# A change to a kernel

A Trainium2 kernel in raw Bass. Each change is traced through the code before it is run; then its result is given, and at the end why.

## The inputs

From the reference program:

~~~python
D_MODEL = 1024
BATCH = 1
SEQ = 1024
DEPTH = 2
DEC_BATCH = 8
DEC_SEQ = 16
PAST_LEN = 256
CHUNK = 64
N_A_LAYERS = DEPTH // 2
N_B_LAYERS = DEPTH - N_A_LAYERS
EPS = 1e-6
GLA_HEADS = 4
GLA_DK = D_MODEL // 2 // GLA_HEADS
GLA_DV = D_MODEL // GLA_HEADS
GLA_GATE_RANK = 16
GLA_TAU = 16.0
GLA_BLOCK = 64
GLA_IN = 2 * GLA_HEADS * GLA_DK + 2 * GLA_HEADS * GLA_DV + GLA_GATE_RANK
ATT_HEADS = 16
ATT_DH = D_MODEL // ATT_HEADS
N_PAST_CHUNKS = 8
BAND_PAST = N_PAST_CHUNKS * CHUNK
BAND = BAND_PAST + CHUNK
REL_CLIP = 128
NEG_INF = -1e30
D_FF = -(-8 * D_MODEL // (3 * 256)) * 256
kernel_name = "yoco_gla_chunkband_stream_step"
_drawn_inputs = setup_inputs
def setup_inputs(seed: int = 0) -> dict:
    key = jax.random.key(seed)
    ks = jax.random.split(key, 24)
    f32 = jnp.float32
    win = min(BAND_PAST, PAST_LEN)
    nrm = lambda k, shape, s: jax.random.normal(k, shape, f32) * s
    return {
        "x_prompt": nrm(ks[0], (BATCH, SEQ, D_MODEL), 1.0),
        "x_sample": nrm(ks[1], (DEC_BATCH, DEC_SEQ, D_MODEL), 1.0),
        "state_gla": nrm(ks[2], (N_A_LAYERS, DEC_BATCH, GLA_HEADS, GLA_DK, GLA_DV), 1.0),
        "cache_k": nrm(ks[3], (DEC_BATCH, win, ATT_HEADS, ATT_DH), 1.0),
        "cache_v": nrm(ks[4], (DEC_BATCH, win, ATT_HEADS, ATT_DH), 1.0),
        "norm_mix": 1.0 + nrm(ks[5], (DEPTH, D_MODEL), 0.02),
        "norm_ffn": 1.0 + nrm(ks[6], (DEPTH, D_MODEL), 0.02),
        "norm_final": 1.0 + nrm(ks[7], (D_MODEL,), 0.02),
        "gla_w_in": nrm(ks[8], (N_A_LAYERS, D_MODEL, GLA_IN), D_MODEL ** -0.5),
        "gla_w_gate2": nrm(ks[9], (N_A_LAYERS, GLA_GATE_RANK, GLA_HEADS * GLA_DK), GLA_GATE_RANK ** -0.5),
        "gla_b_gate": nrm(ks[10], (N_A_LAYERS, GLA_HEADS * GLA_DK), 0.1),
        "gla_norm": 1.0 + nrm(ks[11], (N_A_LAYERS, GLA_HEADS * GLA_DV), 0.02),
        "gla_w_out": nrm(ks[12], (N_A_LAYERS, GLA_HEADS * GLA_DV, D_MODEL), (GLA_HEADS * GLA_DV) ** -0.5),
        "kv_norm": 1.0 + nrm(ks[13], (D_MODEL,), 0.02),
        "w_kv": nrm(ks[14], (D_MODEL, 2 * ATT_HEADS * ATT_DH), D_MODEL ** -0.5),
        "attn_w_q": nrm(ks[15], (N_B_LAYERS, D_MODEL, ATT_HEADS * ATT_DH), D_MODEL ** -0.5),
        "attn_rel_bias": nrm(ks[16], (N_B_LAYERS, ATT_HEADS, 2 * REL_CLIP + 1), 0.5),
        "attn_w_out": nrm(ks[17], (N_B_LAYERS, ATT_HEADS * ATT_DH, D_MODEL), (ATT_HEADS * ATT_DH) ** -0.5),
        "ffn_w_gate": nrm(ks[18], (DEPTH, D_MODEL, D_FF), D_MODEL ** -0.5),
        "ffn_w_up": nrm(ks[19], (DEPTH, D_MODEL, D_FF), D_MODEL ** -0.5),
        "ffn_w_down": nrm(ks[20], (DEPTH, D_FF, D_MODEL), D_FF ** -0.5),
    }
def setup_inputs(seed=0):
    import zlib
    import numpy as np
    out = dict(_drawn_inputs(seed))
    spreads = {}
    factors = {'norm_ffn': 2.968, 'norm_final': 8.212, 'gla_norm': 4.575, 'kv_norm': 7.534}
    for name, (base, spread) in spreads.items():
        noise = np.random.default_rng([zlib.crc32(name.encode()), seed]).standard_normal(out[name].shape)
        drawn = base * np.exp(spread * noise) if base else spread * noise
        out[name] = __import__('jax').numpy.asarray(drawn.astype(out[name].dtype))
    for name, factor in factors.items():
        out[name] = (out[name] * factor).astype(out[name].dtype)
    return out
~~~

## The kernel

This version passes the check below. Parts that the changes do not touch are left out, as marked.

~~~python
from contextlib import ExitStack, contextmanager
import concourse.bass as bass
from concourse import mybir
F32 = mybir.dt.float32
F32R = mybir.dt.float32r
I32 = mybir.dt.int32
ALU = mybir.AluOpType
ACT = mybir.ActivationFunctionType
P = 128
D = 1024
DK = D // P
SEQ = 1024
DEC_B, DEC_S = 8, 16
DEC = DEC_B * DEC_S
TOK = SEQ + DEC
NT = TOK // P
GRP = 384
# ... lines 18 to 23 stand in the diff
PAIRS = HEADS // 2
PAST = 256
CHUNK = 64
# ... lines 27 to 32 left out
HALF = TOK // 2
GS, AHEAD = 3, 2
O_PARTS = [(h, slice(c * (DK // 2), (c + 1) * (DK // 2)), slice(g * (HALF // 2), (g + 1) * (HALF // 2)))
# ... lines 36 to 39 left out
def operands(nc, S, ctx, tag):
    S.x_hi = ctx.enter_context(nc.sbuf_tensor(f"{tag}_x_hi", [P, DK, TOK], F32R))
    S.x_lo = ctx.enter_context(nc.sbuf_tensor(f"{tag}_x_lo", [P, DK, TOK], F32R))
def f32(ap):
    return ap.bitcast(F32)
@contextmanager
def semaphores(nc):
    made = []
    def sem(name):
        made.append(nc.alloc_semaphore(name))
        return made[-1]
    yield sem
# ... lines 52 to 57 left out
def begin(nc, S, a):
    with semaphores(nc) as sem:
        made, strip_in, strip_made, strip_kept = (
            sem(n) for n in ("consts_made", "strip_in", "strip_made", "strip_kept"))
        x_in = [sem(f"x_in{i}") for i in range(NT)]
# ... lines 63 to 68 stand in the diff
            strip = ctx.enter_context(nc.sbuf_tensor("bias_strip", [HEADS, STRIP], F32))
            xt = ctx.enter_context(nc.sbuf_tensor("x_rows", [P, NT, D], F32))
            ps = ctx.enter_context(nc.psum_tensor("x_ps", [P, 2, D], F32))
            block = ctx.enter_context(nc.Block())
            rows = [a["x_prompt"][0, i * P:(i + 1) * P, :] for i in range(NT - 1)]
# ... lines 74 to 80 stand in the diff
                    sp.dma_start(xt[:, i, :], rows[i]).then_inc(x_in[i], 16)
                    if i == 0:
                        sp.dma_start(S.gains[:, G_MIX0, :], a["norm_mix"][0].rearrange("(k p) -> p k", p=P),
                                     allow_slow_non_contiguous=True).then_inc(gain_in, 16)
                        sp.dma_start(table[:], a["attn_rel_bias"][0]).then_inc(strip_in, 16)
                    if i == 3:
                        sp.dma_start(a_raw.rearrange("p (k n) -> p k n", n=RANK), w_in[:, :, GLA_IN - RANK:]).then_inc(a_in, 16)
# ... lines 88 to 101 left out
            def _(act):
                act.wait_ge(gain_in, 16)
                for t in range(2):
                    act.wait_ge(taken, NG * (t + 1))
                    for k in range(DK):
                        cols = slice(t * GRP, (t + 1) * GRP)
                        m = act.activation(S.mix_x_hi[:, k, cols], S.res[:, k, cols], ACT.Copy,
                                           scale=S.gains[:, G_MIX0, k:k + 1])
# ... lines 110 to 116 stand in the diff
                for i in range(NT):
                    dve.wait_ge(turned, i + 1)
                    dve.tensor_copy(S.res[:, :, i * P:(i + 1) * P],
                                    ps[:, i % 2, :].rearrange("p (k t) -> p k t", t=P)).then_inc(taken, 1)
                    if i == 1:
                        dve.wait_ge(strip_in, 16)
                        dve.tensor_scalar(strip[:, STRIP_C:], table[:, ::-1], -1.0, None, ALU.mult).then_inc(strip_made, 1)
                        dve.tensor_scalar(strip[:, :STRIP_C], table[:, 2 * CLIP:].to_broadcast([HEADS, STRIP_C]), -1.0,
                                          None, ALU.mult).then_inc(strip_made, 1)
            @block.gpsimd
            def _(pool):
# ... lines 128 to 153 left out
                step(pool.memset(S.stream[:], 1.0))
                step(pool.affine_select(S.stream[:], S.stream[:], [[-DEC_S, DEC_B]], ALU.is_ge, 0.0, base=0,
# ... lines 156 to 163 stand in the diff
    def __init__(self, nc, S, sem, ctx, tag, gain, sums, spread, final=False, acc=None):
        self.S, self.gain, self.sums, self.spread, self.final = S, gain, sums, spread, final
        self.squared, self.paired, self.added = sem(f"{tag}_squared"), sem(f"{tag}_paired"), sem(f"{tag}_added")
        self.summed, self.rooted, self.inverse = sem(f"{tag}_summed"), sem(f"{tag}_rooted"), sem(f"{tag}_inverse")
        self.diagonal, self.spread_out = sem(f"{tag}_diagonal"), sem(f"{tag}_spread")
        self.normed, self.rounded = sem(f"{tag}_normed"), sem(f"{tag}_rounded")
        self.low = [sem(f"{tag}_low{i}") for i in range(2)]
        self.work = ctx.enter_context(nc.sbuf_tensor(f"{tag}_work", [P, self.BUFS, GRP], F32))
        self.acc = ctx.enter_context(nc.sbuf_tensor(f"{tag}_acc", [P, NG, GRP], F32)) if acc is None else acc
        self.rms = ctx.enter_context(nc.sbuf_tensor(f"{tag}_rms", [P, NT], F32))
    def chunk(self, tensor, c):
        t, k = divmod(c, DK)
        return tensor[:, k, t * GRP:(t + 1) * GRP]
# ... lines 177 to 182 left out
    def squares(self, act):
        for q in range(NG * DK // 2):
# ... lines 185 to 187 left out
            act.activation(self.work[:, q % 2 * 2:q % 2 * 2 + 2, :], self.S.res[:, 2 * i:2 * i + 2, t * GRP:(t + 1) * GRP],
                           ACT.Square).then_inc(self.squared, 1)
    def root(self, act):
        act.wait_ge(self.summed, NG)
        act.activation(self.rms[:], self.sums[:, :NT], ACT.Sqrt, bias=self.S.eps[:], scale=1.0 / D).then_inc(self.rooted, 1)
    def round(self, act):
        for c in range(NG * DK):
            act.wait_ge(self.normed, c + 1)
            act.copy(self.chunk(self.S.x_hi, c), self.work[:, c % self.BUFS, :]).then_inc(self.rounded, 1)
# ... lines 197 to 199 left out
    def sum_all(self, pe):
        for t in range(NG):
            pe.wait_ge(self.added, (t + 1) * DK // 2)
            for i in range(NG):
                tile = t * NG + i
                m = pe.matmul(self.sums[:, tile:tile + 1], self.acc[:, t, i * P:(i + 1) * P], self.S.ones[:, :1])
            m.then_inc(self.summed, 1)
    def spread_all(self, pe):
        for t in range(NG):
            pe.wait_ge(self.diagonal, t + 1)
            pe.matmul(self.spread[t], self.S.ones[:], self.acc[:, t, :]).then_inc(self.spread_out, 1)
# ... lines 211 to 213 left out
    def statistics(self, dve):
        for q in range(NG * DK // 2):
            t, i = divmod(q, DK // 2)
            a, b = self.work[:, q % 2 * 2, :], self.work[:, q % 2 * 2 + 1, :]
            dve.wait_ge(self.squared, q + 1)
            if i == 0:
                dve.tensor_tensor(self.acc[:, t, :], a, b, ALU.add).then_inc(self.added, 1)
# ... lines 221 to 224 left out
            dve.tensor_tensor(self.acc[:, t, :], self.acc[:, t, :], a, ALU.add).then_inc(self.added, 1)
# ... lines 226 to 228 left out
        for t in range(NG):
            dve.tensor_tensor(self.acc[:, t, :].rearrange("p (i c) -> p i c", c=P),
                              self.S.ident[:].unsqueeze(1).to_broadcast([P, NG, P]),
                              self.rms[:, t * NG:(t + 1) * NG].unsqueeze(2).to_broadcast([P, NG, P]),
                              ALU.mult).then_inc(self.diagonal, 1)
    def normalise(self, dve):
        for c in range(NG * DK + 2):
            if c < NG * DK:
# ... lines 237 to 239 left out
                if not self.final and c >= self.BUFS:
                    by, done = self.splitter(c - self.BUFS)
                    dve.wait_ge(self.low[by], done + 1)
                x = self.chunk(self.S.res, c)
                out = x if self.final else self.work[:, c % self.BUFS, :]
                if self.gain is None:
                    dve.tensor_tensor(out, x, self.spread[t], ALU.mult).then_inc(self.normed, 1)
                else:
                    dve.scalar_tensor_tensor(out, x, self.S.gains[:, self.gain, k:k + 1], self.spread[t], ALU.mult,
                                             ALU.mult).then_inc(self.normed, 1)
            if c >= 2 and not self.final and self.splitter(c - 2)[0] == 0:
                self.split(dve, c - 2)
    def split(self, engine, c):
        engine.wait_ge(self.rounded, c + 1)
        engine.tensor_tensor(self.chunk(self.S.x_lo, c), self.work[:, c % self.BUFS, :], f32(self.chunk(self.S.x_hi, c)),
                             ALU.subtract).then_inc(self.low[self.splitter(c)[0]], 1)
# ... lines 256 to 259 left out
    def ready(self, pe, t):
# ... lines 261 to 263 left out
        for by in range(2):
            pe.wait_ge(self.low[by], sum(self.splitter(c)[0] == by for c in range((t + 1) * DK)))
class LateNorm(Norm):
    def __init__(self, nc, S, sem, ctx, tag, gain, sums, spread, acc=None):
        super().__init__(nc, S, sem, ctx, tag, gain, sums, [spread[t % len(spread)] for t in range(NG)], acc=acc)
        self.places = len(spread)
        self.kept = sem(f"{tag}_kept")
# ... lines 271 to 282 left out
    def split(self, dve, t):
        for c in range(t * DK, (t + 1) * DK):
# ... lines 285 to 291 left out
            m.then_inc(self.low[0], 1)
    def keep(self, act):
        for t in range(NG):
            act.wait_ge(self.spread_out, t + 1)
            act.copy(self.work[:, t, :], self.spread[t]).then_inc(self.kept, 1)
    def spread_all(self, pe):
        for t in range(NG):
# ... lines 299 to 301 left out
            pe.matmul(self.spread[t], self.S.ones[:], self.acc[:, t, :]).then_inc(self.spread_out, 1)
    def ready(self, pe, t):
        pe.wait_ge(self.low[0], (t + 1) * DK)
class FirstNorm(LateNorm):
    def split(self, dve, t):
        for c in range(t * DK, (t + 1) * DK):
# ... lines 308 to 311 left out
            dve.scalar_tensor_tensor(lo, x, self.S.gains[:, self.gain, k:k + 1], f32(hi), ALU.mult, ALU.subtract
                                     ).then_inc(self.low[0], 1)
    def ready(self, pe, t, k=DK - 1):
        pe.wait_ge(self.low[0], t * DK + k + 1)
class PreparedNorm(LateNorm):
    def round_last(self, act):
        for t in range(NG):
            c = t * DK + DK - 1
            act.copy(self.chunk(self.S.x_hi, c), self.chunk(self.S.res, c)).then_inc(self.rounded, 1)
    def square_last(self, act, place):
        act.activation(place, self.S.res[:, DK - 1, :], ACT.Square).then_inc(self.squared, 1)
    def split(self, dve, t):
        for c in range(t * DK, (t + 1) * DK):
# ... lines 325 to 327 left out
            dve.tensor_tensor(lo, x, f32(hi), ALU.subtract).then_inc(self.low[0], 1)
    def gather_last(self, dve, place):
        total = self.acc[:].rearrange("p t g -> p (t g)")
        dve.wait_ge(self.squared, 1)
        dve.tensor_tensor(total, total, place, ALU.add).then_inc(self.added, 1)
# ... lines 333 to 338 left out
    def invert(self, dve):
# ... lines 340 to 342 left out
        for t in range(NG):
            dve.tensor_tensor(self.acc[:, t, :].rearrange("p (i c) -> p i c", c=P),
                              self.S.ident[:].unsqueeze(1).to_broadcast([P, NG, P]),
                              self.rms[:, t * NG:(t + 1) * NG].unsqueeze(2).to_broadcast([P, NG, P]),
                              ALU.mult).then_inc(self.diagonal, 1)
    def ready(self, pe, t, k):
        pe.wait_ge(self.low[0], t * DK + k + 1)
def keep_strips(sp, S, quarter):
    h = slice(quarter * HEADS // 4, (quarter + 1) * HEADS // 4)
    sp.dma_start(S.strips[h], S.strip_rows[h].unsqueeze(1).to_broadcast([HEADS // 4, P, STRIP])).then_inc(S.strips_kept, 16)
# ... lines 353 to 360 left out
def fetch_out_operands(sp, dst, S, n):
    h, k, cols = O_PARTS[n]
    return sp.dma_start(dst[h][:, k, cols], S.o_rows.rearrange("(k p) t -> p k t", p=P)[
        :, k, h * HALF + cols.start:h * HALF + cols.stop])
def ffn(nc, S, tag, w_out, gain, w_gate, w_up, w_down, y_rows=None, first_weights=(), under_way=()):
    NB = 288
# ... lines 367 to 381 left out
    TOKEN_PARTS = [slice(0, 512), slice(512, 1024), slice(1024, TOK)] if y_rows else THIRDS
# ... lines 383 to 399 left out
    SEQ = [(i, n, b) for i in range(FT) for n, b in schedule(i)] + DOWN
# ... lines 401 to 424 left out
    with semaphores(nc) as sem:
        def s(name):
            return sem(f"{tag}_{name}")
# ... lines 428 to 454 left out
        with ExitStack() as ctx:
            x_sum = S.ahead
            x_lo = ctx.enter_context(nc.sbuf_tensor(f"{tag}_x_lo", [P, 2, 7, KH, NB], F32R))
            with nc.sbuf_tensor(f"{tag}_w_whole", [P, R_OUT, 512], F32) as w_sum:
# ... lines 459 to 493 left out
            def bank(*x):
                if len(x) == 2:
                    cols = tokens_of(*x)
# ... lines 497 to 734 left out
            def _(pe):
# ... lines 736 to 751 left out
                def sum_out(n):
# ... lines 753 to 761 left out
                    cols = slice(g * NB, (g + 1) * NB)
# ... lines 763 to 850 left out
            def _(act):
# ... lines 852 to 882 left out
                def round_o(n):
                    h, k, cols = O_PARTS[n]
# ... lines 885 to 1007 left out
                def y_scale(t, m):
                    act.wait_ge(added, ADDED[len(UNITS) - DK + m, t])
                    x = S.res[:, m, TOKEN_PARTS[t]]
                    width = TOKEN_PARTS[t].stop - TOKEN_PARTS[t].start
# ... lines 1012 to 1046 left out
            def _(dve):
# ... lines 1048 to 1055 left out
                def difference(b, o, x, y, after=None):
                    if after:
                        dve.wait_ge(x_made, STEPS[b, after])
                    dve.tensor_tensor(x_place(2, b, o), x_place(2, b, x), x_place(2, b, y), ALU.subtract).then_inc(x_made, 1)
                def low(b, o):
                    dve.wait_ge(x_rounded, ROUNDS[b, o])
                    dve.wait_ge(x_made, STEPS[b, READ_BY[o]])
                    dve.tensor_tensor(x_place(1, b, o), x_place(2, b, o), f32(x_place(0, b, o)),
                                      ALU.subtract).then_inc(x_made, 1)
# ... lines 1065 to 1112 left out
                def hidden(i, b, h):
# ... lines 1114 to 1116 left out
                    dve.tensor_tensor(g, g, sets[b][:, P1 if h else U, :], ALU.mult).then_inc(hid_done[b], 1)
                def low_o(n):
                    h, k, cols = O_PARTS[n]
                    dve.wait_ge(o_rounded, n + 1)
                    dve.tensor_tensor(o_lo[h][:, k, cols], o_raw[h][:, k, cols], f32(o_hi[h][:, k, cols]),
                                      ALU.subtract).then_inc(o_low, 1)
# ... lines 1123 to 1223 left out
                def y_gather(t, m):
# ... lines 1225 to 1228 left out
                    width = TOKEN_PARTS[t].stop - TOKEN_PARTS[t].start
                    dve.wait_ge(y_gathered, t * DK + m)
                    total = y_sums[t % 2][:, :width]
                    dve.tensor_tensor(total, total, y_squares[m % 2][:, :width], ALU.add).then_inc(y_gathered, 1)
# ... lines 1233 to 1236 left out
                def y_take(i):
# ... lines 1238 to 1242 left out
                    dve.tensor_scalar(yt[i % 3], y_turn[1], y_rms[:, i:i + 1], None, ALU.mult).then_inc(y_taken[1], 1)
# ... lines 1244 to 1264 left out
def mixer(nc, S, a, tag):
# ... lines 1266 to 1268 left out
    VW = GLA_DV
    VT = VW // P
    BLK = GLA_BLOCK
    NB = SEQ // BLK
# ... lines 1273 to 1305 left out
        kind, h, _ = x
# ... lines 1307 to 1338 left out
    with semaphores(nc) as sem:
        def s_(name):
            return sem(f"{tag}_{name}")
        spilled, small_in, gains_in = s_("res_kept"), s_("small_in"), s_("gains_in")
        loaded = [s_(f"w_loaded{i}") for i in range(ST)]
        w_rounded, w_split = s_("w_rounded"), s_("w_split")
        filled = s_("sums_filled")
        done = {"a": s_("a_done"), "k": s_("kq_done"), "v": s_("v_done"), "g": s_("g_done")}
        done["q"] = done["k"]
        turn_filled = s_("turn_filled")
        taken = [s_(f"turn_taken{i}") for i in range(2)]
        softplus, decay, grown, scaled, lasts = (s_(n) for n in ("softplus", "decay", "grown", "scaled", "lasts"))
# ... lines 1351 to 1356 stand in the diff
        rooted, inverse, gated = s_("rooted"), s_("inverse"), s_("gated")
        m_ready = s_("mixed_ready")
        m_sent, st_in, st_out = S.mixed_sent, s_("state_in"), S.states_out
        with ExitStack() as ctx:
            def sb(name, shape, dt=F32):
                return ctx.enter_context(nc.sbuf_tensor(f"{tag}_{name}", shape, dt))
            def pb(name, shape):
                return ctx.enter_context(nc.psum_tensor(f"{tag}_{name}", shape, F32))
            sb("front", [P, 2 * DK * TOK + 6 * D])
            S.x_hi, S.x_lo, stage, w_hi, w_lo = S.mix_x_hi, S.mix_x_lo, S.mix_stage, S.mix_w_hi, S.mix_w_lo
            wv_hi, wv_lo = sb("wv_hi", [P, 2, D], F32R), sb("wv_lo", [P, 2, D], F32R)
            flat = S.res[:].rearrange("p k t -> p (k t)")
            v = flat[:, :2 * TOK].rearrange("p (i d) -> p i d", d=VW)
            gate = flat[:, 2 * TOK:4 * TOK].rearrange("p (i d) -> p i d", d=VW)
# ... lines 1371 to 1378 stand in the diff
            soft, least, ln, b_sum = (sb(n, [P, GRP]) for n in ("soft", "least", "ln", "b"))
            eb = sb("eb", [P, 2, GRP])
            last = sb("eb_last", [P, 2, NB + DEC_B])
# ... lines 1382 to 1387 left out
            st = sb("state", [P, STATES, VW])
            st_fin = sb("state_last", [P, VW])
            sc = sb("scores", [P, 3, P])
# ... lines 1391 to 1396 stand in the diff
            ups = pb("update_ps", [P, 2, 512])
            tps = pb("turn_ps", [P, 2, 512])
            stream_banks = (sps[:], ops[:], ups[:, 0, :], ups[:, 1, :])
            norm = FirstNorm(nc, S, sem, ctx, f"{tag}_norm", G_MIX0, tps[:, 0, :], [tps[:, 1, :GRP]], acc)
# ... lines 1401 to 1404 left out
            def width(x):
                return VW if x[0] in "vg" else GRP
# ... lines 1407 to 1413 stand in the diff
                engine.wait_ge(taken[FILL[x] % 2], FILL[x] // 2 + 1)
            def weights(x):
# ... lines 1416 to 1422 stand in the diff
                return stage[:, UNIT[x] % ST, :DK * RANK if x[0] == "a" else D]
            def block_tokens(i):
# ... lines 1425 to 1430 left out
            def _(sp):
                fetched = [MADE]
                def fetch(x):
# ... lines 1434 to 1439 left out
                    if kind in "vg":
                        col = 2 * NQK + (NV if kind == "g" else 0) + h * VW
                        src = w_in[:, 4 * half:4 * half + 4, col:col + VW]
                    elif kind == "a":
                        src = w_in[:, :, GLA_IN - RANK:]
                    else:
                        col = (NQK if kind == "k" else 0) + h * P
# ... lines 1447 to 1456 left out
                def send_streams(h, part):
                    sp.wait_ge(stepped, h * (NB + DEC_B) + NB + part.stop)
                    sp.dma_start(a["state_gla_sample"][0, part, h, :, :].rearrange("b k v -> k b v"), st_s[:, part]
# ... lines 1460 to 1466 stand in the diff
                             ).then_inc(small_in, 16)
                sp.dma_start(S.res_rows, S.res[:]).then_inc(spilled, 16)
# ... lines 1469 to 1510 left out
            def _(pool):
                def split_unit_(x):
# ... lines 1513 to 1515 left out
                    pool.tensor_tensor(lo, staged(x), f32(hi), ALU.subtract).then_inc(w_split, 1)
                def make_k2(n):
                    h, i = at_slot(n)
                    t = i // NG
                    pool.wait_ge(done["k"], COUNT["k", h, t])
# ... lines 1521 to 1524 left out
                    pool.tensor_tensor(k2[:, n % 2, :].rearrange("p (n t) -> p n t", t=length),
                                       kq[:, 0, i * P:(i + 1) * P].rearrange("p (n t) -> p n t", t=length),
                                       last[:, h % 2, first:first + blocks].unsqueeze(2).to_broadcast([P, blocks, length]),
                                       ALU.mult).then_inc(k2_made, 1)
                def spread_queries(h):
                    pool.wait_ge(done["k"], COUNT["q", h, NG - 1])
# ... lines 1531 to 1537 left out
                def spread_values(h):
                    pool.wait_ge(done["v"], COUNT["v", h, SAMPLE])
                    if h:
                        pool.wait_ge(u_filled, h * NT)
# ... lines 1542 to 1547 stand in the diff
                pool.wait_ge(parity_made, 1)
                pool.tensor_tensor(parity[:], parities[:, 0], parities[:, 1], ALU.add).then_inc(parity_made, 1)
                pool.wait_ge(parity_made, 2)
# ... lines 1551 to 1564 left out
            def _(pe):
                def piece(x, first, last_):
                    kind, h, t = x
                    n = PLACE[x]
                    if first == 0:
# ... lines 1570 to 1574 left out
                        if old is not None:
                            pe.wait_ge(done[ITEMS[old][0]], COUNT[ITEMS[old]])
                    dst = sums_bank(x)
                    for k in range(first, last_):
                        if kind in "vg":
                            cols, w = slice(t * P, (t + 1) * P), slice(k % 4 * VW, (k % 4 + 1) * VW)
                            m = product(pe, dst, S.x_hi[:, k, cols], S.x_lo[:, k, cols], wv_hi[:, k // 4, w],
                                        wv_lo[:, k // 4, w], k == 0, k == DK - 1)
# ... lines 1583 to 1589 stand in the diff
                                        k == 0, k == DK - 1)
                    if last_ == DK:
                        m.then_inc(filled, 1)
# ... lines 1593 to 1595 left out
                        pe.wait_ge(taken[n % 2], n // 2)
                    return tps[:, n % 2, :]
                def fill(x):
# ... lines 1599 to 1605 stand in the diff
                    elif kind == "k":
                        pe.wait_ge(k2_made, n + 1)
                        m = pe.transpose(bank(x)[:, :P], k2[:, n % 2, :], S.ident[:])
                    else:
                        pe.wait_ge(gated, n + 1)
                        dst = bank(x)
                        for j in range(VT):
                            m = pe.transpose(dst[:, j * P:(j + 1) * P], og[:, n % 3, j * P:(j + 1) * P], S.ident[:])
                    m.then_inc(turn_filled, 1)
                def scores(s):
                    h, i = at_slot(s)
                    pe.wait_ge(done["q"], COUNT["q", h, i // NG])
# ... lines 1618 to 1621 left out
                    else:
                        for x in BEGIN[2:HELD]:
                            pe.wait_ge(done[x[0]], COUNT[x])
                    cols = slice(i * P, (i + 1) * P)
                    pe.matmul(sps[:, :P], kq[:, 0, cols], kq[:, 1, cols]).then_inc(s_filled, 1)
                def update(s):
                    h, i = at_slot(s)
                    is_taken(pe, ("k", s))
                    if i == 0:
                        pe.wait_ge(done["v"], COUNT["v", h, NT - 1])
# ... lines 1632 to 1711 left out
            def _(act):
                def round_weights(x):
# ... lines 1714 to 1717 left out
                    act.copy(weights(x)[0], staged(x)).then_inc(w_rounded, 1)
                def take_v(x):
# ... lines 1720 to 1724 left out
                    act.activation(v[:, i, :], sums_bank(x), ACT.Copy, scale=norm.rms[:, i:i + 1]).then_inc(done["v"], 1)
                def take_gate(x):
# ... lines 1727 to 1730 left out
                    act.activation(gate[:, i, :], sums_bank(x), ACT.Silu, scale=norm.rms[:, i:i + 1]).then_inc(done["g"], 1)
# ... lines 1732 to 1744 left out
                def take(x):
# ... lines 1746 to 1748 left out
                    if kind == "l":
# ... lines 1750 to 1752 left out
                        act.activation(soft[:], src[:, :GRP], ACT.Identity, bias=bg[:, h:h + 1]).then_inc(softplus, 1)
                        act.activation(ln[:], src[:, :GRP], ACT.Abs, bias=bg[:, h:h + 1]).then_inc(signal, 1)
                    elif kind == "k":
                        if n >= 2:
                            act.wait_ge(u_filled, n - 1)
                        act.copy(k2t[:, n % 2, :], src[:, :P]).then_inc(signal, 1)
# ... lines 1759 to 1773 left out
                def grow(n):
                    act.wait_ge(decay, 3 * n + 3)
                    if n:
                        act.wait_ge(done["q"], COUNT["q", (n - 1) // NG, (n - 1) % NG])
# ... lines 1778 to 1785 left out
                norm.keep(act)
                act.wait_ge(norm.inverse, 1)
# ... lines 1788 to 1794 stand in the diff
                    round_weights(x)
                for t in range(NG):
                    take(("l", t))
# ... lines 1798 to 1827 left out
                    take(("o", (H - 1) * NT + i))
                    send_mixed(act, (H - 1) * NT + i)
            @block.vector
# ... lines 1831 to 1839 stand in the diff
                    if n:
                        dve.wait_ge(decay, 3 * n)
                    dve.tensor_scalar(least[:], soft[:], 0.0, None, ALU.min).then_inc(decay, 1)
                    dve.wait_ge(softplus, 3 * n + 3)
                    dve.wait_ge(decay, 3 * n + 1)
                    dve.tensor_tensor(least[:], least[:], ln[:], ALU.subtract).then_inc(decay, 1)
                    dve.wait_ge(decay, 3 * n + 2)
                    if n:
                        dve.wait_ge(grown, 2 * n)
                    dve.tensor_tensor_scan(b_sum[:], reset[:, t // 2, :], least[:], 0.0, ALU.mult, ALU.add
                                           ).then_inc(decay, 1)
                def scales(n):
# ... lines 1852 to 1863 left out
                    for c in range(2):
                        dve.tensor_tensor(eb[:, c, :], eb[:, c, :], norm.work[:, t, :], ALU.mult).then_inc(scaled, 1)
                def take_kq(x):
# ... lines 1867 to 1879 left out
                    dst = kq[:, 1 if kind == "q" else 0, t * GRP:(t + 1) * GRP]
                    if kind == "q":
                        m = dve.scalar_tensor_tensor(dst, sums_bank(x), GLA_DK ** -0.5, eb[:, 0, :], ALU.mult, ALU.mult)
                    else:
                        m = dve.tensor_tensor(dst, sums_bank(x), eb[:, 1, :], ALU.mult)
                    m.then_inc(done["k"], 1)
# ... lines 1886 to 1892 left out
                def step(s):
                    h, i = at_slot(s)
                    dve.wait_ge(u_filled, s + 1)
                    for c in range(2):
# ... lines 1897 to 1909 left out
                        else:
                            m = dve.scalar_tensor_tensor(dst, st[:, n % STATES, :], last[:, h % 2, n:n + 1], src,
                                                         ALU.mult, ALU.add)
                        m.then_inc(stepped, 1)
                def step_stream(h, n):
                    dve.wait_ge(u_filled, (h + 1) * NT)
                    dve.wait_ge(o_filled, (h + 1) * NT)
                    dve.scalar_tensor_tensor(st_s[:, n, :], st_s[:, n, :], last[:, h % 2, NB + n:NB + n + 1],
                                             stream_banks[n // 2][:, n % 2 * VW:(n % 2 + 1) * VW],
                                             ALU.mult, ALU.add).then_inc(stepped, 1)
# ... lines 1920 to 1925 left out
                def gate_out(n):
                    h, i = at_slot(n)
                    last_head = h == H - 1
                    if i % NG == 0 if last_head else i == 0:
# ... lines 1930 to 1933 left out
                        dve.wait_ge(done["g"], COUNT["g", h, part.stop - 1])
                    if n >= 3:
                        dve.wait_ge(turn_filled, FILL["o", n - 3] + 1)
                    dve.scalar_tensor_tensor(og[:, n % 3, :], o[:, i, :], rms[:, i:i + 1], gate[:, i, :], ALU.mult,
                                             ALU.mult).then_inc(gated, 1)
# ... lines 1939 to 1946 left out
                for t in range(1, NG):
                    norm.split(dve, t)
# ... lines 1949 to 1954 stand in the diff
                    decays(t)
                    scales(t)
# ... lines 1957 to 1983 left out
def attention(nc, S, a, tag):
# ... lines 1985 to 1994 left out
    VW = 2 * P
# ... lines 1996 to 1999 left out
    def width(j):
        return P * min(j + 1, BAND_T) if j < PROMPT else SW
    def parts(j):
        w = width(j)
# ... lines 2004 to 2051 left out
        kind, n, _ = x
# ... lines 2053 to 2072 left out
    with semaphores(nc) as sem:
        spilled = sem("att_res_kept")
        loaded = [sem(f"att_w_loaded{i}") for i in range(ST)]
        w_scaled, w_rounded, w_split = sem("att_w_scaled"), sem("att_w_rounded"), sem("att_w_split")
        filled = sem("att_sums_filled")
        qk_done, v_done = sem("att_qk_done"), sem("att_v_done")
        bias_in, bias_s_in, masked, masked_s = (sem(f"att_{n}") for n in ("bias_in", "bias_s_in", "masked", "masked_s"))
        kc_in, vc_in = sem("att_kcache_in"), sem("att_vcache_in")
        qz_done = sem("att_qz")
        s_filled, biased = sem("att_scores_filled"), sem("att_biased")
        exped, inverse, scaled = sem("att_exp"), sem("att_inverse"), sem("att_probs")
        turn_filled = sem("att_turn_filled")
        taken = [sem(f"att_turn_taken{i}") for i in range(2)]
        o_ready = sem("att_o_ready")
        o_sent = S.turned_sent
        rows_ready, rows_sent = sem("att_rows_ready"), sem("att_rows_sent")
        v_sent = [sem(f"att_v_sent{i}") for i in range(2)]
        with ExitStack() as ctx:
            def sb(name, shape, dt=F32):
                return ctx.enter_context(nc.sbuf_tensor(f"att_{name}", shape, dt))
            def pb(name, shape):
                return ctx.enter_context(nc.psum_tensor(f"att_{name}", shape, F32))
# ... lines 2095 to 2117 left out
            norm = PreparedNorm(nc, S, sem, ctx, f"{tag}_norm", None, tps[:, 0, :], [tps[:, 1, :GRP], tps[:, 0, :GRP]], squares)
# ... lines 2119 to 2121 left out
            def sums_bank(n, w):
                if n < 4:
                    return sps[:, n // 2, n % 2 * 512:n % 2 * 512 + w]
                return gps[:, n % 2, :w]
# ... lines 2126 to 2132 left out
            def _(sp):
# ... lines 2134 to 2182 left out
                def keep_rows(stream):
                    for nm in "kv":
                        old, new = (a[n].rearrange("b s h d -> b (s h d)")[stream:stream + 1]
                                    for n in (f"cache_{nm}", f"cache_{nm}_sample"))
                        sp.dma_start(new[:, :(PAST - DEC_S) * D], old[:, DEC_S * D:]).then_inc(S.caches_kept, 16)
# ... lines 2188 to 2319 left out
            def _(pe):
                def piece(x, first, last):
# ... lines 2322 to 2333 left out
                    if kind == "v":
                        dst, cols = sums_bank(at, VW), slice(t * P, (t + 1) * P)
# ... lines 2336 to 2339 left out
                    else:
                        dst, cols, slot = sums_bank(at, GRP), slice(t * GRP, (t + 1) * GRP), "kq".index(kind)
# ... lines 2342 to 2589 left out
            def _(dve):
                def take_qk(x):
                    kind, p, t = x
                    cols = slice(t * GRP, (t + 1) * GRP)
# ... lines 2594 to 2657 left out
def build(nc, a):
    with ExitStack() as ctx:
        def sb(name, shape, dt=F32):
            return ctx.enter_context(nc.sbuf_tensor(name, shape, dt))
        def dram(name, shape):
            return nc.dram_tensor(name, shape, F32, kind="Internal").ap()
        S = Shared()
        with nc.sbuf_tensor("spare_below", [P, 2 * TOK], F32), nc.sbuf_tensor("spare", [P, 2, 2, 512], F32R) as S.spare:
            pass
        S.res = sb("res", [P, DK, TOK])
        S.ident, S.ones, S.eps = sb("ident", [P, P]), sb("ones", [P, P]), sb("eps", [P, 1])
        S.causal, S.stream, S.own_mask = sb("causal", [P, 2, P]), sb("stream", [P, DEC_B]), sb("own_mask", [P, 2, P])
        S.gains = sb("gains", [P, 6, DK])
        with nc.sbuf_tensor("first_operands", [P, 2, 7, DK // 2, HALF // 2], F32) as S.ahead:
            pass
        with ExitStack() as front:
            def first(name, shape, dt=F32):
                return front.enter_context(nc.sbuf_tensor(f"mix_{name}", shape, dt))
# ... lines 2676 to 2678 left out
        with ExitStack() as front:
            def early(name, shape, dt=F32):
                return front.enter_context(nc.sbuf_tensor(f"att_{name}", shape, dt))
# ... lines 2682 to 2686 left out
        S.o_rows = dram("o_rows", [D, TOK])
        S.res_rows = dram("res_rows", [P, DK, TOK])
        S.hid_rows = dram("hid_rows", [D_FF // P, P, TOK])
        S.strip_rows = dram("strip_rows", [HEADS, STRIP])
        S.strips = dram("strips", [HEADS, P, STRIP])
        S.caches_kept, S.strips_kept = nc.alloc_semaphore("caches_kept"), nc.alloc_semaphore("strips_kept")
        S.ahead_go, S.ahead_o = ([nc.alloc_semaphore(f"{n}{i}") for i in range(AHEAD)] for n in ("ahead_go", "ahead_o"))
        S.mixed_sent = [nc.alloc_semaphore(f"mixed_sent{i}") for i in range(3)]
        S.states_out = nc.alloc_semaphore("states_out")
        S.turned_sent = [nc.alloc_semaphore(f"turned_sent{i}") for i in range(3)]
# ... lines 2697 to 2727 left out
~~~

## The check

Each version is built for the chip and then run in the instruction-level simulator with its race detector on. The run must end, and the outputs must be finite and agree with the reference within bounds. A version can fail by a data race, a semaphore race, a deadlock, NaN or inf, wrong values, a read of memory that it has not written, or a refusal by the build. The simulator fills memory that was never written with NaN and refuses most reads of bytes that still belong to an earlier tile.

## Change 1, to the kernel above

~~~diff
--- before.py
+++ after.py
@@ -18,6 +18,7 @@
 NG = TOK // GRP
 EPS = 1e-6
 GLA_H, GLA_DK, GLA_DV, GLA_BLOCK, GLA_TAU, RANK = 4, 128, 256, 64, 16.0, 16
+STACK = 96
 NQK, NV = GLA_H * GLA_DK, GLA_H * GLA_DV
 GLA_IN = 2 * NQK + 2 * NV + RANK
 HEADS, DH = 16, 64
@@ -63,6 +64,7 @@
         turned, taken = sem("x_turned"), sem("x_taken")
         gain_in, a_in = sem("first_gain_in"), sem("a_w_in")
         rounded, a_rounded, a_split = sem("x_rounded"), sem("a_w_rounded"), sem("a_w_split")
+        a_cleared = sem("a_w_cleared")
         with ExitStack() as ctx:
             ctx.enter_context(nc.sbuf_tensor("begin_front", [P, 2 * DK * TOK + 6 * D], F32))
             table = ctx.enter_context(nc.sbuf_tensor("bias_table", [HEADS, 2 * CLIP + 1], F32))
@@ -74,7 +76,10 @@
             rows.append(a["x_sample"].rearrange("b s d -> (b s) d"))
             IDENT = 2
             w_in = a["gla_w_in"][0].rearrange("(k p) n -> p k n", p=P)
-            a_raw, a_hi, a_lo = (S.mix_stage[:, 0, :DK * RANK], S.mix_w_hi[:, 0, :DK * RANK], S.mix_w_lo[:, 0, :DK * RANK])
+            a_raw = S.mix_stage[:, 0, :DK * RANK]
+            a_hi, a_lo = (w[:, 0, :DK * STACK].rearrange("p (k c n) -> p k c n", k=DK, c=STACK // RANK)
+                          for w in (S.mix_w_hi, S.mix_w_lo))
+            a_thrice = a_raw.rearrange("p (k n) -> p k n", n=RANK).unsqueeze(2).to_broadcast([P, DK, 3, RANK])
             @block.sync
             def _(sp):
                 for i in range(NT):
@@ -110,7 +115,8 @@
                     m.then_inc(rounded, 1)
                     if t == 0:
                         act.wait_ge(a_in, 16)
-                        act.copy(a_hi, a_raw).then_inc(a_rounded, 1)
+                        act.wait_ge(a_cleared, 2)
+                        act.copy(a_hi[:, :, ::2], a_thrice).then_inc(a_rounded, 1)
                 act.wait_ge(rounded, 2)
             @block.vector
             def _(dve):
@@ -156,8 +162,11 @@
                                         channel_multiplier=1))
                 step(pool.affine_select(S.stream[:], S.stream[:], [[DEC_S, DEC_B]], ALU.is_ge, 0.0,
                                         base=DEC_S - 1, channel_multiplier=-1))
+                for x in (a_hi, a_lo):
+                    pool.memset(x[:, :, 1::2].bitcast(F32), 0.0).then_inc(a_cleared, 1)
+                pool.wait_ge(a_cleared, 2)
                 pool.wait_ge(a_rounded, 1)
-                pool.tensor_tensor(a_lo, a_raw, f32(a_hi), ALU.subtract).then_inc(a_split, 1)
+                pool.tensor_tensor(a_lo[:, :, ::2], a_thrice, f32(a_hi[:, :, ::2]), ALU.subtract).then_inc(a_split, 1)
                 pool.wait_ge(a_split, 1)
 class Norm:
     BUFS = 4
@@ -1351,6 +1360,7 @@
         prepared = s_("prepared")
         k2_made, spread_made, qz_made = s_("k2_made"), s_("spread_made"), s_("qz_made")
         parity_made = s_("parity_made")
+        w2_cleared, w2_in, w2_made, rank_made = s_("w2_cleared"), s_("w2_in"), s_("w2_made"), s_("rank_made")
         s_filled, masked = s_("scores_filled"), s_("masked")
         u_filled, stepped = s_("update_filled"), s_("stepped")
         o_filled, o_kept, squared = s_("out_filled"), s_("out_kept"), s_("squared")
@@ -1371,8 +1381,8 @@
             o = flat[:, 4 * TOK:6 * TOK].rearrange("p (i d) -> p i d", d=VW)
             kq = flat[:, 6 * TOK:].rearrange("p (n t) -> p n t", t=TOK)
             acc = sb("squares", [P, NG, GRP])
-            rank = acc[:RANK].rearrange("p n t -> p (n t)")
-            w2 = sb("w_gate2", [RANK, NQK])
+            rank = sb("rank", [STACK, TOK], F32R)
+            w2 = sb("w_gate2", [STACK, NQK], F32R)
             bg = sb("b_gate", [P, H])
             ng = sb("norm_gain", [P, H * VT])
             reset = sb("reset", [P, 2, GRP])
@@ -1391,6 +1401,7 @@
             sq = sb("square", [P, VW])
             ss, rms = sb("sums", [P, NT]), sb("rms", [P, NT])
             og = sb("out_gated", [P, 3, VW])
+            w2_raw = og[:STACK].rearrange("p n d -> p (n d)")[:, :NQK]
             mix = sb("mixed", [P, 3, VT, P])
             gps = pb("sums_ps", [P, 2, 512])
             sps, ops = pb("score_ps", [P, 512]), pb("out_ps", [P, 512])
@@ -1407,7 +1418,7 @@
             def sums_bank(x):
                 n = PLACE[x]
                 place = (gps[:, 0], gps[:, 1], sps[:], ops[:], ups[:, 0], ups[:, 1])[n] if n < HELD else gps[:, n % 2]
-                return place[:RANK if x[0] == "a" else P, :width(x)]
+                return place[:STACK if x[0] == "a" else P, :width(x)]
             def turn_bank(x):
                 return tps[:, FILL[x] % 2, :]
             def is_taken(engine, x):
@@ -1416,7 +1427,7 @@
                 kind, _, half = x
                 if kind in "vg":
                     return wv_hi[:, half, :], wv_lo[:, half, :]
-                n = (DK * RANK) if kind == "a" else D
+                n = (DK * STACK) if kind == "a" else D
                 slot = 1 if kind == "q" else 0
                 return w_hi[:, slot, :n], w_lo[:, slot, :n]
             def staged(x):
@@ -1460,7 +1471,9 @@
                                  ).then_inc(st_out, 16)
                 for x in UNITS[MADE:MADE + ST]:
                     fetch(x)
-                sp.dma_start(w2[:], a["gla_w_gate2"][0]).then_inc(small_in, 16)
+                sp.wait_ge(w2_cleared, 1)
+                for n in range(3):
+                    sp.dma_start(w2_raw[2 * n * RANK:(2 * n + 1) * RANK], a["gla_w_gate2"][0]).then_inc(w2_in, 16)
                 sp.dma_start(bg[:], a["gla_b_gate"].rearrange("l (h p) -> p (l h)", p=P), allow_slow_non_contiguous=True
                              ).then_inc(small_in, 16)
                 sp.dma_start(ng[:], a["gla_norm"].rearrange("l (n p) -> p (l n)", p=P), allow_slow_non_contiguous=True
@@ -1542,6 +1555,7 @@
                     for c in range(2):
                         pool.tensor_tensor(vs[:, c, :], v[:, SAMPLE, :], parity[:, c:c + 1].to_broadcast([P, VW]),
                                            ALU.mult).then_inc(spread_made, 1)
+                pool.memset(w2_raw, 0.0).then_inc(w2_cleared, 1)
                 pool.memset(qz[:], 0.0).then_inc(qz_made, 1)
                 pairs = S.stream[:].rearrange("p (a c) -> p a c", c=2)
                 pool.tensor_tensor(parities[:], pairs[:, :2], pairs[:, 2:], ALU.add).then_inc(parity_made, 1)
@@ -1583,7 +1597,7 @@
                         else:
                             if kind == "a":
                                 norm.ready(pe, t, k)
-                            wide = RANK if kind == "a" else P
+                            wide = STACK if kind == "a" else P
                             cols, w = slice(t * GRP, (t + 1) * GRP), slice(k * wide, (k + 1) * wide)
                             hi, lo = weights((kind, h, 0))
                             m = product(pe, dst, hi[:, w], lo[:, w], S.x_hi[:, k, cols], S.x_lo[:, k, cols],
@@ -1599,7 +1613,7 @@
                     kind, n = x
                     if kind == "l":
                         h, t = divmod(n, NG)
-                        pe.wait_ge(small_in, 48)
+                        pe.wait_ge(w2_made, 2)
                         pe.wait_ge(done["a"], t + 1)
                         dst = bank(x)
                         m = pe.matmul(dst[:, :GRP], w2[:, h * P:(h + 1) * P], rank[:, t * GRP:(t + 1) * GRP])
@@ -1788,7 +1802,9 @@
                 act.wait_ge(spilled, 16)
                 for x in UNITS[3:5]:
                     round_weights(x)
-                act.wait_ge(small_in, 48)
+                act.wait_ge(small_in, 32)
+                act.wait_ge(w2_in, 48)
+                act.copy(w2[:], w2_raw).then_inc(w2_made, 1)
                 for i in range(NT):
                     take_v(("v", 0, i))
                 for x in UNITS[5:EARLY]:
@@ -1831,9 +1847,18 @@
             def _(dve):
                 def take_rank(t):
                     x = ("a", 0, t)
+                    cols, high, low = slice(t * GRP, (t + 1) * GRP), slice(0, 4 * RANK), slice(4 * RANK, STACK)
                     dve.wait_ge(filled, PLACE[x] + 1)
-                    dve.tensor_tensor(rank[:, t * GRP:(t + 1) * GRP], sums_bank(x), norm.work[:RANK, t, :],
-                                      ALU.mult).then_inc(done["a"], 1)
+                    if t:
+                        dve.wait_ge(done["a"], t)
+                    dve.tensor_tensor(least[low], sums_bank(x)[low], norm.work[low, t, :], ALU.mult).then_inc(rank_made, 1)
+                    dve.tensor_tensor(rank[high, cols], sums_bank(x)[high], norm.work[high, t, :], ALU.mult
+                                      ).then_inc(rank_made, 1)
+                    dve.wait_ge(rank_made, 3 * t + 2)
+                    dve.tensor_copy(rank[low, cols], least[low]).then_inc(rank_made, 1)
+                    dve.wait_ge(rank_made, 3 * t + 3)
+                    dve.tensor_tensor(rank[low, cols], least[low], f32(rank[low, cols]), ALU.subtract
+                                      ).then_inc(done["a"], 1)
                 def decays(n):
                     h, t = divmod(n, NG)
                     dve.wait_ge(softplus, 3 * n + 1)
@@ -1949,6 +1974,9 @@
                 norm.statistics(dve)
                 dve.wait_ge(norm.kept, NG)
                 dve.wait_ge(spilled, 16)
+                low = slice(2 * RANK, 3 * RANK)
+                dve.wait_ge(w2_made, 1)
+                dve.tensor_tensor(w2[low], w2_raw[low], f32(w2[low]), ALU.subtract).then_inc(w2_made, 1)
                 for t in range(NG):
                     take_rank(t)
                 for t in range(NG):
~~~

### Trace

1. The diff, in order.
- `STACK = 96`: six groups of 16 rows.
- `begin`: semaphore `a_cleared`. `a_hi`/`a_lo` become [128, 8, 6, 16] views of slot 0 of `mix_w_hi`/`mix_w_lo`, and `a_thrice` broadcasts the staged weight three times.
- ACT in `begin`: waits `a_cleared` 2, then writes groups 0, 2, 4 of `a_hi`.
- Pool in `begin`: zeroes groups 1, 3, 5 of both views, then writes groups 0, 2, 4 of `a_lo`.
- `mixer` semaphores: `w2_cleared`, `w2_in`, `w2_made`, `rank_made`.
- `rank` gets its own F32R tensor [96, 1152]; `w2` becomes F32R [96, 512]; `w2_raw` is a view of `og`.
- `sums_bank`, `weights` and `wide` use 96.
- SP: three loads into `w2_raw`. Pool: clears it first. ACT: rounds it. DVE: makes the low group. PE: waits `w2_made` 2.
- `take_rank`: four DVE instructions per `t`, with `least[64:96]` as scratch.

2. Arithmetic. The stacked weight puts the rank value r on PSUM rows 0-15, 32-47 and 64-79, and zero elsewhere. Rows 0-63 of `rank` hold the rounded r; rows 64-95 hold r minus its rounding. `w2` rows 0-15 and 64-79 hold the rounded weight, and `low = slice(2 * RANK, 3 * RANK)`, rows 32-47, the remainder. The sum over 96 rows is hi·hi + hi·(weight low) + (rank low)·hi. The values are right.

3. `begin` order. Is each byte written before use? Pool zeroes groups 1, 3, 5 and raises `a_cleared` to 2. ACT waits 2 and writes groups 0, 2, 4; Pool waits `a_rounded` 1 and subtracts. Pool's memsets precede its own wait on ACT, so there is no cycle. 8·96 = 768 elements are below the slot bound `D` = 1024 that `weights` uses. The views have three free dims. Every column block that PE reads, `hi[:, k*96:(k+1)*96]`, is covered.

4. Legality. The `low` operands in `take_rank` are PSUM rows 64-95, `work` rows 64-95, `least` rows 64-95 and `rank` rows 64-95. Their SBUF inputs start in the same quadrant, as the Trainium skill's Vector page asks. The `high` ones start at 0, and the `w2` subtract starts at 32 on both inputs. Each instruction has at most one PSUM input. The zero groups of the F32R weights are written through `.bitcast(F32)`; zero is its own rounding, but what the builder thinks of that producer is not printed, and the Trainium skill does not say.

5. `w2` chain. Pool's `memset(w2_raw, 0.0)` raises `w2_cleared` to 1; SP waits it and issues three loads to rows 0-15, 32-47, 64-79, 16 each on `w2_in`. ACT waits the full 48, copies all 96 rows, and `w2_made` is 1. DVE waits 1, subtracts, and `w2_made` is 2. PE waits 2. `small_in` now has two DMAs, 32, and the only printed waits on it were changed. All 96 rows are written.

6. Can the new DVE wait on ACT deadlock? `w2_made` 1 comes after ACT's `round_weights` for `UNITS[3:5]`. If those waited for `done["a"]`, DVE could not supply it. The waits inside `round_weights` are left out; nothing printed closes that cycle.

7. `og` reuse. `gate_out` first writes `og` much later on DVE. ACT's read is covered by DVE's `w2_made` 1. DVE's own read raises `w2_made` to 2, which PE waits for before fill `("l", 0)`; softplus and decays follow that. This is ordered.

8. `take_rank`, by hand. t = 0: `least[low]` and `rank[high]` bring `rank_made` to 2; wait 2; copy, 3; wait 3; subtract, `done["a"]` = 1. t = 1: wait `done["a"]` 1, then counts 5 and 6, `done["a"]` = 2. t = 2: wait 2, counts 8 and 9, `done["a"]` = 3. Within the loop each read-after-write has its wait, and the rewrite of `least[low]` at t = 1 and 2 waits for the previous subtract that reads it. PE's wait `done["a"], t + 1` covers both halves of `rank`, since the subtract issues after both earlier counts were met.

9. What follows the loop on the same engine? The last instruction is `tensor_tensor(rank[low, cols], least[low], ...)` of t = 2, raising `done["a"]` to 3. The next DVE work is `decays(0)`: `dve.wait_ge(softplus, 3 * n + 1)`, i.e. 1; `if n:` skips the `decay` wait; then `tensor_scalar(least[:], soft[:], ...)` overwrites `least` on all 128 partitions, rows 64-95 included. Is the t = 2 read of `least[low]` ordered before that write? DVE has no wait on `done["a"]` 3 here.

10. Could `softplus` 1 carry it? It comes from ACT's take of `("l", 0)`, fed by PE's fill with `pe.wait_ge(done["a"], t + 1)`, which is 1. ACT has by then taken nine `v` items. With six places, and gps banks 0 and 1 reused afterwards, bank reuse gives `done["a"]` 1 and 2 if the three `a` items come first; the third bank is waited for in `scores`, through `BEGIN[2:HELD]`. No printed edge gives 3. The order of `BEGIN` and of PE's program is left out.

11. Does queue order on DVE close it? The Trainium skill's Vector page warns that its drain is not a data-visibility fence and shows same-engine reads after writes going stale; for a write after a read it gives no guarantee the race detector must accept. The code treats that case as needing a wait: `dve.wait_ge(decay, 3 * n)` orders the scan's read of `least` before the next rewrite, and the new `dve.wait_ge(done["a"], t)` does the same inside the loop. The hand-over from `take_rank(2)` to `decays(0)` has neither.

12. Space. `rank` adds 1152·4 = 4608 bytes per partition; `w2` keeps 2048. The total cannot be formed from the printed lines (STATES and several buffers are missing).

13. Weighing. Values, counts and initial contents hold. The suspect access is the rewrite of `least` in `decays(0)` against the last read in `take_rank(2)`; in time the two lie far apart, but no printed wait joins them. It ranks above the unseen wait in `round_weights`, the F32 memset and the space total. The forecast is a data race on `least`, held moderately, since an unseen PE wait or detector credit for queue order would let the version pass.

Verdict before the run: it fails with a data race (chance of passing: 45 in 100).

### Result

The version failed with a data race.

~~~text
RaceCondition: Single-core race (core 0)
WRITE(mix_least) without proper synchronization with prior op READ(mix_least) which is DVE instruction #78, but this WRITE is only synchronized with DVE instructions through #77.
Prior Instruction I-5115 : DVE TensorTensor wait:S[mix_rank_made]>=9 out=[dt.float32r@mix_rank_set+74496:[[1152, 32], [1, 384]]] in=[dt.float32@mix_least_set+24576:[[384, 32], [1, 384]], dt.float32@mix_rank_set+74496:[[1152, 32], [1, 384]]] op=AluOpType.subtract  update:S[mix_a_done]++1
Current Instruction I-5117 : DVE TensorScalarPtr wait:S[mix_softplus]>=1 out=[dt.float32@mix_least_set:[[384, 128], [1, 384]]] in=[dt.float32@mix_soft_set:[[384, 128], [1, 384]], 0] op0=AluOpType.min reverse0=False op1=AluOpType.bypass reverse1=False apply_transpose=False is_tensor_scalar_addr=False is_scalar_tensor_tensor=False is_tensor_tensor_scan=False negate_second_output=False  update:S[mix_decay]++1
~~~

## Trying a fix

Step 9 found this: I-5115, DVE #78 with `rank_made` >= 9, is the last subtract of `take_rank(2)`; I-5117 is the `least` write of `decays(0)`. The repair waits for `done["a"]` 3 once, right after the loop.

~~~diff
--- before.py
+++ after.py
@@ -1980,4 +1980,5 @@
                 for t in range(NG):
                     take_rank(t)
+                dve.wait_ge(done["a"], NG)
                 for t in range(NG):
                     decays(t)
~~~

Only the subtract of each `take_rank` raises `done["a"]`, so count 3 proves that the last read of `least[64:96]` is over before `decays(0)` writes. The wait is on earlier DVE work and cannot close a cycle; it adds no bytes or increments. Later reads of `least` already have `decay` waits. The remaining risk is another fault that this race hid, in reuse of `og` or in left-out lines, or in the values. Chance of passing: 86 in 100.

The patched version passed the check.

The pass confirms that awaiting `done["a"]` 3 closes the reported pair, and no further race appeared. The patch cures the fault by a true order. It keeps all of the change. No other printed place needs mending. The pass does not isolate each hunk of change 1, and the patched version was not run on a chip.

## Why change 1 failed

The message shows that the checker gave queue order on DVE no credit for this write after a read. Before the change `take_rank` did not touch `least`, so in the printed lines `decays(0)` was its first user and needed no wait behind `if n:`.

Harm on a chip is not to be expected. I-5115 starts its SBUF operands at partition 64 and I-5117 starts its own at partition 0. By a model on the Trainium skill's Vector page, an instruction whose start quadrant differs from the one last read or written is held until every earlier Vector instruction has finished. By that model the write could not overtake the read; the patch adds a semaphore order that the checker can see. The write here also follows a round trip through PE and ACT that begins with `done["a"]` 1.

The trace in hindsight. Steps 9 to 11 decided it, and they hold. The result settles step 10's doubt: whatever the left-out order of `BEGIN` is, no edge carried `done["a"]` 3 to the write. Step 10's account of bank reuse was conditional on left-out lines. Step 6 (waits inside `round_weights`) and step 4 (F32 memset under F32R weights) rested on left-out or unknown behaviour; the patched version keeps both pieces of code, so neither fails this check. Step 12's open space total is settled likewise.

To carry over. When a change borrows an existing buffer as scratch, find the next writer of that buffer and check that its first trip, where an `if n:` guard may drop the usual wait, is ordered after the scratch's last reader by a wait of its own, by a chain of waits or by an explicit drain or barrier, even on the same VectorE queue.
